# A change to a kernel

A Trainium2 kernel in Tile for eight cores. Each change is traced through the code before it is run; then its result is given, and at the end why.

## The inputs

From the reference program:

~~~python
D_MODEL = 1024
BATCH = 1
SEQ = 512
DEPTH = 2
N_EVEN = (DEPTH + 1) // 2
N_ODD = DEPTH // 2
D_A = D_MODEL // 2
D_B = D_MODEL // 2
CONV_A = 31
CONV_B = 3
D_IN_EVEN = 2 * D_A + 3 * D_B
D_RNN = D_MODEL
RNN_BLOCK = 256
RNN_HEADS = D_RNN // RNN_BLOCK
CONV_C = 4
LRU_C = 8.0
N_EXPERTS = 16
N_EXPERT_GROUPS = 4
EXPERTS_PER_GROUP = N_EXPERTS // N_EXPERT_GROUPS
TOP_K = 2
D_EXPERT = D_MODEL
MOE_BLOCK = 128
LN_EPS = 1e-5
ALPHA = (2.0 * DEPTH) ** 0.25
BETA = (8.0 * DEPTH) ** -0.25
kernel_name = "hybrid_conformer_shortconv_rglru_grouped_moe_deepnorm"
_drawn_inputs = setup_float32
def setup_float32(seed: int = 0) -> dict:
    key = jax.random.key(0)
    ks = jax.random.split(key, 26)
    nrm = lambda k, shape, s: jax.random.normal(k, shape, jnp.float32) * s
    a0 = jax.random.uniform(ks[19], (N_ODD, D_RNN), jnp.float32, 0.9, 0.999)
    s0 = a0 ** (1.0 / LRU_C)
    lam = jnp.log(s0) - jnp.log1p(-s0)
    return {
        "x": nrm(ks[0], (BATCH, SEQ, D_MODEL), 1.0),
        "ln1_g": 1.0 + nrm(ks[1], (DEPTH, D_MODEL), 0.02),
        "ln1_b": nrm(ks[2], (DEPTH, D_MODEL), 0.02),
        "ln2_g": 1.0 + nrm(ks[3], (DEPTH, D_MODEL), 0.02),
        "ln2_b": nrm(ks[4], (DEPTH, D_MODEL), 0.02),
        "even_w_in": nrm(ks[5], (N_EVEN, D_MODEL, D_IN_EVEN), D_MODEL ** -0.5),
        "even_a_dw": nrm(ks[6], (N_EVEN, CONV_A, D_A), CONV_A ** -0.5),
        "even_a_dw_b": nrm(ks[7], (N_EVEN, D_A), 0.02),
        "even_a_ln_g": 1.0 + nrm(ks[8], (N_EVEN, D_A), 0.02),
        "even_a_ln_b": nrm(ks[9], (N_EVEN, D_A), 0.02),
        "even_b_dw": nrm(ks[10], (N_EVEN, CONV_B, D_B), CONV_B ** -0.5),
        "even_w_out": nrm(ks[11], (N_EVEN, D_A + D_B, D_MODEL), BETA * (D_A + D_B) ** -0.5),
        "odd_w_in": nrm(ks[12], (N_ODD, D_MODEL, 2 * D_RNN), D_MODEL ** -0.5),
        "odd_c_dw": nrm(ks[13], (N_ODD, CONV_C, D_RNN), CONV_C ** -0.5),
        "odd_c_dw_b": nrm(ks[14], (N_ODD, D_RNN), 0.02),
        "odd_w_gate_a": nrm(ks[15], (N_ODD, RNN_HEADS, RNN_BLOCK, RNN_BLOCK), RNN_BLOCK ** -0.5),
        "odd_b_gate_a": nrm(ks[16], (N_ODD, RNN_HEADS, RNN_BLOCK), 0.02),
        "odd_w_gate_x": nrm(ks[17], (N_ODD, RNN_HEADS, RNN_BLOCK, RNN_BLOCK), RNN_BLOCK ** -0.5),
        "odd_b_gate_x": nrm(ks[18], (N_ODD, RNN_HEADS, RNN_BLOCK), 0.02),
        "odd_lam": lam,
        "odd_w_out": nrm(ks[20], (N_ODD, D_RNN, D_MODEL), BETA * D_RNN ** -0.5),
        "w_router": nrm(ks[21], (D_MODEL, N_EXPERTS), D_MODEL ** -0.5),
        "b_router": nrm(ks[22], (N_EXPERTS,), 0.01),
        "moe_w1": nrm(ks[23], (DEPTH, N_EXPERTS, D_MODEL, D_EXPERT), D_MODEL ** -0.5),
        "moe_w3": nrm(ks[24], (DEPTH, N_EXPERTS, D_MODEL, D_EXPERT), D_MODEL ** -0.5),
        "moe_w2": nrm(ks[25], (DEPTH, N_EXPERTS, D_EXPERT, D_MODEL), BETA * D_EXPERT ** -0.5),
    }
def setup_float32(seed=0):
    import zlib
    import numpy as np
    out = dict(_drawn_inputs(seed))
    spreads = {}
    factors = {'even_a_ln_g': 3.03, 'even_a_ln_b': 4.335, 'odd_b_gate_a': 32.962, 'odd_b_gate_x': 8.0}
    for name, (base, spread) in spreads.items():
        noise = np.random.default_rng([zlib.crc32(name.encode()), seed]).standard_normal(out[name].shape)
        drawn = base * np.exp(spread * noise) if base else spread * noise
        out[name] = __import__('jax').numpy.asarray(drawn.astype(out[name].dtype))
    for name, factor in factors.items():
        out[name] = (out[name] * factor).astype(out[name].dtype)
    return out
def setup_inputs():
    return {k: jnp.asarray(v).astype(jnp.bfloat16) for k, v in setup_float32(0).items()}
~~~

## The kernel

This version passes the check below.

~~~python
import numpy as np
import ml_dtypes
import concourse.bass as bass
from concourse import mybir
BF = mybir.dt.bfloat16
F32 = mybir.dt.float32
AF = mybir.ActivationFunctionType
ALU = mybir.AluOpType
AX = mybir.AxisListType
GROUP = [list(range(8))]
ALPHA = float((2.0 * 2) ** 0.25)
EPS = 1e-5
P = 128
CAP = 128
IN_W = 289
W0 = 67
OWN = 64
def input_shard_spec():
    c = ("core_a", "core_b", "hbm")
    g = ("core_a", "core_b")
    return {
        "even_a_dw": (None, None, g),
        "even_a_dw_b": (None, g),
        "even_b_dw": (None, None, g),
        "moe_w1": (None, c, None, None),
        "moe_w3": (None, c, None, None),
        "moe_w2": (None, c, None, None),
    }
def _tables():
    eye = np.eye(P, dtype=np.float32)
    tri = (np.arange(P)[:, None] < np.arange(P)[None, :]).astype(np.float32)
    iota = np.broadcast_to(np.arange(P, dtype=np.float32)[None, :], (P, P))
    one = np.ones((P, P), np.float32)
    consts = np.concatenate([eye, 0.5 * eye, one, one / 1024.0, one / 512.0, tri, iota], axis=1)
    core = np.zeros((8, P, 16), np.float32)
    for c in range(8):
        core[c, :, 9] = c % 2
        if c > 0:
            core[c, :, c - 1] = 1.0
            core[c, :, 8] = 1.0
    bf = ml_dtypes.bfloat16
    block = np.zeros((24, 24, 64), np.float32)
    for r in range(24):
        block[r, r, :] = 1.0
    return consts.astype(bf), block.reshape(24, 1536).astype(bf), core.reshape(8 * P, 16)
def kernel(tc, ins, outs):
    from contextlib import ExitStack
    nc = tc.nc
    with ExitStack() as ctx:
        ctx.enter_context(tc.manual_schedule())
        _body(ctx, tc, nc, ins, outs[0])
def _body(ctx, tc, nc, ins, out):
    pool = ctx.enter_context(tc.sbuf_pool(name="one", bufs=1))
    wpool = ctx.enter_context(tc.sbuf_pool(name="w", bufs=11))
    fpool = ctx.enter_context(tc.sbuf_pool(name="f", bufs=12))
    bpool = ctx.enter_context(tc.sbuf_pool(name="b", bufs=7))
    spool = ctx.enter_context(tc.sbuf_pool(name="s", bufs=2))
    pspool = ctx.enter_context(tc.psum_pool(name="ps", bufs=4))
    fxpool = ctx.enter_context(tc.psum_pool(name="fx", bufs=1))
    fx = [fxpool.tile([P, 512], F32, name="fx%d" % i) for i in range(4)]
    for i in range(4):
        nc.vector.memset(fx[i][:], 0.0)
    def ps(shape=(P, 512), dt=F32):
        return pspool.tile(list(shape), dt, tag="ps", name="ps")
    def ft(shape=(P, 8, W0), dt=F32):
        return fpool.tile(list(shape), dt, tag="f", name="ft")
    def bt(shape=(P, 8, W0)):
        return bpool.tile(list(shape), BF, tag="b", name="bt")
    def small(shape, dt=F32, tag=None):
        return spool.tile(list(shape), dt, tag=tag or "s%d" % int(np.prod(shape[1:])), name="sm")
    def bc(ap, shape, axis=1):
        return ap.unsqueeze(axis).to_broadcast(list(shape))
    consts_np, block_np, core_np = _tables()
    consts_d = nc.inline_tensor(consts_np, name="consts_tab")
    block_d = nc.inline_tensor(block_np, name="block_tab")
    core_d = nc.inline_tensor(core_np, name="core_tab")
    x = ins["x"]
    xw_all = wpool.tile([P, 4, 1024], BF, tag="w", name="xw")
    xw, xw2 = xw_all[:, 0:3], xw_all[:, 3]
    winA = wpool.tile([P, 4, 8, P], BF, tag="w", name="winA")
    diagA = wpool.tile([P, 31, P], BF, tag="w", name="diagA")
    xT = wpool.tile([P, 8, IN_W], BF, tag="w", name="xT")
    winB = spool.tile([P, 8, P], BF, tag="mine", name="winB")
    coret = pool.tile([P, 16], F32, name="coret")
    consts = pool.tile([P, 7 * P], BF, name="consts")
    prm = pool.tile([P, P], BF, name="prm")
    adw = pool.tile([P, P], BF, name="adw")
    nc.sync.dma_start(out=adw[0:31, :], in_=ins["even_a_dw"][0])
    nc.scalar.dma_start(out=consts[:], in_=consts_d[:, :])
    ident, half, ones, ones1k, ones512, tri, iota = (consts[:, i * P:(i + 1) * P] for i in range(7))
    nc.sync.dma_start(out=adw[31:34, :], in_=ins["even_b_dw"][0])
    nc.sync.dma_start(out=adw[34:35, :], in_=ins["even_a_dw_b"][:, :])
    sp_pid = nc.sync.partition_id()
    sp_g, sp_h = sp_pid // 2, sp_pid % 2
    act_pid = nc.scalar.partition_id()
    dve_pid = nc.vector.partition_id()
    dve_h, own_h = dve_pid % 2, dve_pid // 4
    wo0 = [wpool.tile([P, 8, 512], BF, tag="w", name="wo0%d" % h) for h in range(2)]
    wo0_d = ins["even_w_out"][0].rearrange("(k p) n -> p k n", p=P)
    nc.sync.dma_start(out=wo0[0][:, 0:3], in_=wo0_d[:, 0:3, 0:512])
    nc.sync.dma_start(out=xw[:, 1, :], in_=x[0, bass.ds(sp_h * 256, P), :])
    nc.sync.dma_start(out=xw[:, 2, :], in_=x[0, bass.ds(sp_h * 256 + P, P), :])
    nc.sync.dma_start(out=xw[64:128, 0, :], in_=x[0, bass.ds(((sp_h + 1) % 2) * 256 + 192, 64), :])
    nc.scalar.dma_start(out=coret[:], in_=core_d[bass.ds(act_pid * P, P), :])
    win0 = ins["even_w_in"][0].rearrange("(k p) n -> p k n", p=P)
    wsec = {}
    for i, (nm, c0) in enumerate((("ag", 512), ("av", 0), ("bc", 1536), ("bx", 2048), ("bb", 1024))):
        wsec[nm] = winA[:, i] if i < 4 else winB[:]
        nc.sync.dma_start(out=wsec[nm], in_=win0[:, :, bass.ds(sp_g * P + c0, P)])
    nc.sync.dma_start(out=xw2[64:128, :], in_=x[0, bass.ds(sp_pid * 64, 64), :])
    nc.sync.dma_start(out=xw2[0:64, :], in_=x[0, bass.ds(((sp_pid + 7) % 8) * 64, 64), :])
    row = 0
    prow = {}
    for nm in ("even_a_ln_g", "even_a_ln_b", "ln1_g", "ln1_b", "ln2_g", "ln2_b", "odd_lam"):
        n = int(np.prod(ins[nm].shape)) // P
        prow[nm] = row
        nc.gpsimd.dma_start(out=prm[row:row + n, :], in_=ins[nm][:, :].rearrange("l (k p) -> (l k) p", p=P))
        row += n
    prow["odd_c_dw"] = row
    nc.gpsimd.dma_start(out=prm[row:row + 32, :], in_=ins["odd_c_dw"][0].rearrange("t (k p) -> (t k) p", p=P))
    row += 32
    wr = pool.tile([P, 8, 16], BF, name="wr")
    nc.gpsimd.dma_start(out=wr[:], in_=ins["w_router"][:, :].rearrange("(k p) n -> p k n", p=P))
    brow = pool.tile([P, 16], BF, name="brow")
    nc.vector.memset(brow[:], 0.0)
    nc.gpsimd.dma_start(out=brow[0:1, :], in_=ins["b_router"][:].rearrange("(o n) -> o n", o=1))
    bias8 = pool.tile([24, P], BF, name="bias8")
    nc.gpsimd.dma_start(out=bias8[0:8, :], in_=ins["odd_c_dw_b"][:, :].rearrange("o (k p) -> (o k) p", p=P))
    nc.gpsimd.dma_start(out=bias8[8:16, :], in_=ins["odd_b_gate_a"][0].rearrange("h (k p) -> (h k) p", p=P))
    nc.gpsimd.dma_start(out=bias8[16:24, :], in_=ins["odd_b_gate_x"][0].rearrange("h (k p) -> (h k) p", p=P))
    block = pool.tile([24, 1536], BF, name="block")
    nc.gpsimd.dma_start(out=block[:], in_=block_d[:, :])
    epst = pool.tile([P, 2], F32, name="epst")
    nc.vector.memset(epst[:, 0:1], EPS)
    nc.vector.memset(epst[:, 1:2], 1e-30)
    dmy = pool.tile([P, 2], F32, name="dmy")
    nc.vector.memset(dmy[:], 1.0)
    def table(fn):
        nc.scalar.activation(dmy[:, 0:1], dmy[:, 1:2], fn)
    def warm(n):
        for _ in range(n):
            nc.tensor.matmul(fx[3][:, 0:P], lhsT=ident, rhs=ident, start=True, stop=True)
    table(AF.Tanh)
    NSLOT = 11
    pending = []
    state = {"free": NSLOT, "tiles": {}}
    def plan(key, src, c0):
        pending.append((key, src, c0))
    def pump(n, gate=False):
        for _ in range(min(n, len(pending))):
            key, src, c0 = pending.pop(0)
            state["free"] -= 1
            assert state["free"] >= 0
            if src is None:
                t = wpool.tile([P, 16, 256], BF, tag="w", name="wg")
                for o in (0, 8):
                    if gate:
                        nc.gpsimd.memset(t[0:1, o, 0:1], 0.0)
                nc.sync.dma_start(out=t[:, 0:8, :], in_=ins["odd_w_gate_a"][0].rearrange("h (k p) j -> p (h k) j", p=P))
                nc.sync.dma_start(out=t[:, 8:16, :], in_=ins["odd_w_gate_x"][0].rearrange("h (k p) j -> p (h k) j", p=P))
            else:
                t = wpool.tile([P, 8, 512], BF, tag="w", name="wt")
                if gate:
                    nc.gpsimd.memset(t[0:1, 0, 0:1], 0.0)
                nc.sync.dma_start(out=t[:], in_=src.rearrange("(k p) n -> p k n", p=P)[:, :, c0:c0 + 512])
            state["tiles"][key] = t
    def wget(key):
        return state["tiles"][key]
    def wfree(n):
        state["free"] += n
    def plan_moe(l):
        for e in range(2):
            w1, w3, w2 = (ins[n][l, e] for n in ("moe_w1", "moe_w3", "moe_w2"))
            for h in range(2):
                plan((l, e, "w1", h), w1, h * 512)
                plan((l, e, "w3", h), w3, h * 512)
            for h in range(2):
                plan((l, e, "w2", h), w2, h * 512)
    state["free"] -= 6
    nc.sync.dma_start(out=wo0[0][:, 3:8], in_=wo0_d[:, 3:8, 0:512])
    nc.sync.dma_start(out=wo0[1][:], in_=wo0_d[:, :, 512:1024])
    for h in range(2):
        state["tiles"][("wo0", h)] = wo0[h]
    plan_moe(0)
    win1 = ins["odd_w_in"][0]
    for h in range(2):
        plan(("wx", h), win1, 1024 + h * 512)
    plan("wg", None, 0)
    for h in range(2):
        plan(("wy", h), win1, h * 512)
    for h in range(2):
        plan(("wo1", h), ins["odd_w_out"][0], h * 512)
    plan_moe(1)
    prmT = pool.tile([P, P], F32, name="prmT")
    adwT = pool.tile([P, 35], F32, name="adwT")
    pt = ps((P, 35))
    nc.tensor.matmul(pt[:], lhsT=adw[0:35, :], rhs=ident[0:35, 0:35], start=True, stop=True)
    nc.vector.tensor_copy(adwT[:], pt[:])
    diagB = pool.tile([P, 3, P], BF, name="diagB")
    for k in range(3):
        nc.vector.tensor_scalar(diagB[:, k, :], ident, scalar1=adwT[:, 31 + k:32 + k], scalar2=None, op0=ALU.mult)
    identm = pool.tile([P, P], BF, name="identm")
    for k in range(31):
        col = adwT[:, k:k + 1]
        if k % 3 == 2:
            nc.scalar.activation(diagA[:, k, :], half, AF.Copy, scale=col)
        else:
            nc.vector.tensor_scalar(diagA[:, k, :], half, scalar1=col, scalar2=None, op0=ALU.mult)
    nc.vector.tensor_scalar(identm[:], ident, scalar1=coret[:, 9:10], scalar2=None, op0=ALU.mult)
    def pcol(nm, i):
        return prmT[:, prow[nm] + i:prow[nm] + i + 1]
    def load_prmT():
        pt2 = ps((P, row))
        nc.tensor.matmul(pt2[:], lhsT=prm[0:row, :], rhs=ident[0:row, 0:row], start=True, stop=True)
        nc.vector.tensor_copy(prmT[:, 0:row], pt2[:])
    diagC = pool.tile([P, 32, P], BF, name="diagC")
    def build_diagC():
        for i in range(32):
            nc.gpsimd.tensor_scalar(diagC[:, i, :], ident, scalar1=pcol("odd_c_dw", i), scalar2=None, op0=ALU.mult)
    spl = pool.tile([P, 8], F32, name="spl")
    def softplus():
        lamc = prmT[:, prow["odd_lam"]:prow["odd_lam"] + 8]
        s0, s1 = small((P, 8), tag="sp0"), small((P, 8), tag="sp1")
        nc.vector.tensor_scalar(s0[:], lamc, scalar1=-1.0, scalar2=None, op0=ALU.mult)
        nc.vector.tensor_tensor(s1[:], s0[:], lamc, op=ALU.max)
        nc.vector.tensor_scalar(s0[:], s0[:], scalar1=0.0, scalar2=None, op0=ALU.max)
        nc.scalar.activation(s1[:], s1[:], AF.Exp, scale=-1.0)
        nc.scalar.activation(s1[:], s1[:], AF.Ln, bias=1.0)
        nc.vector.tensor_tensor(spl[:], s0[:], s1[:], op=ALU.add)
        nc.vector.tensor_scalar(spl[:], spl[:], scalar1=-4.0, scalar2=None, op0=ALU.mult)
    def stats_tail(pm, n):
        mean = small((P, n), tag="st0")
        nc.vector.tensor_copy(mean[:], pm[:, 0, :])
        msq = small((P, n), tag="st1")
        nc.vector.tensor_tensor(msq[:], mean[:], mean[:], op=ALU.mult)
        var = small((P, n), tag="st2")
        nc.vector.scalar_tensor_tensor(var[:], in0=pm[:, 1, :], scalar=EPS, in1=msq[:], op0=ALU.add, op1=ALU.subtract)
        rstd = small((P, n), tag="st4")
        nc.scalar.activation(rstd[:], var[:], AF.Abs_reciprocal_sqrt)
        return mean, rstd
    def normalize(z, y, pm, nk, n):
        mean, rstd = stats_tail(pm, n)
        nc.vector.tensor_tensor(z[:], y[:], bc(mean[:], (P, nk, n)), op=ALU.subtract)
        return rstd
    def layer_norm(xb, halves, off, n, poff, g, b, l, then, dt=F32, after=lambda h, o: None):
        y, ysq, ybf = ft((P, 8, n)), bt((P, 8, n)), bt((P, 8, n))
        pm = ps((P, 2, n))
        sls = [slice(h * 4, h * 4 + 4) for h in range(2)]
        warm(8)
        for h, sl in enumerate(sls):
            nc.vector.scalar_tensor_tensor(y[:, sl, :], in0=xb[:, sl, off:off + n], scalar=ALPHA,
                                           in1=halves[h][:, :, poff:poff + n], op0=ALU.mult, op1=ALU.add)
            nc.scalar.activation(ysq[:, sl, :], y[:, sl, :], AF.Square)
            nc.vector.tensor_copy(ybf[:, sl, :], y[:, sl, :])
        for r, src in enumerate((ybf, ysq)):
            for k in range(8):
                nc.tensor.matmul(pm[:, r, :], lhsT=ones1k, rhs=src[:, k, :], start=(k == 0), stop=(k == 7))
        warm(48)
        z, o = ft((P, 8, n)), ft((P, 8, n), dt)
        rstd = normalize(z, y, pm, 8, n)
        then()
        for h, sl in enumerate(sls):
            nc.vector.tensor_tensor(z[:, sl, :], z[:, sl, :], bc(rstd[:], (P, 4, n)), op=ALU.mult)
            for k in range(h * 4, h * 4 + 4):
                gg, bb = pcol(g, l * 8 + k), pcol(b, l * 8 + k)
                if k in (0, 1, 4):
                    nc.scalar.activation(o[:, k, :], z[:, k, :], AF.Identity, scale=gg, bias=bb)
                else:
                    nc.vector.tensor_scalar(o[:, k, :], z[:, k, :], scalar1=gg, scalar2=bb, op0=ALU.mult, op1=ALU.add)
            after(h, o)
        return o
    every = pool.tile([P, 4, 1024], BF, name="every")
    everyg = pool.tile([P, 4, 16], BF, name="everyg")
    AGPAT = "R (p a) f -> S (R p) a f"
    AGSZ = {"p": 16, "a": 4}
    wrf = pool.tile([P, 8, 16], F32, name="wrf")
    def to_tokens(src_bf, off):
        pt = ps((64, 1024), BF)
        for k in range(8):
            nc.tensor.transpose(pt[:, k * P:(k + 1) * P], src_bf[:, k, off:off + 64], ident)
        return pt
    def route_logits(xf, off):
        pl = ps((64, 16))
        for k in range(8):
            nc.tensor.matmul(pl[:], lhsT=xf[:, k, off:off + 64], rhs=wrf[:, k, :], start=(k == 0), stop=False)
        nc.tensor.matmul(pl[:], lhsT=ones[:, 0:64], rhs=brow[:], start=False, stop=True)
        return pl
    def route(pl):
        nmx = small((64, 1), tag="r1")
        nc.vector.tensor_reduce(nmx[:], pl[:], axis=AX.X, op=ALU.max, negate=True)
        e = small((64, 4, 4), tag="r16a")
        nc.scalar.activation(e[:].rearrange("p a b -> p (a b)"), pl[:], AF.Exp, bias=nmx[:])
        m1 = small((64, 4), tag="r4a")
        nc.vector.tensor_reduce(m1[:], e[:], axis=AX.X, op=ALU.max)
        eq = small((64, 4, 4), tag="r16b")
        m1b = bc(m1[:], (64, 4, 4), 2)
        nc.vector.tensor_tensor(eq[:], e[:], m1b, op=ALU.is_equal)
        e2 = small((64, 4, 4), tag="r16c")
        nc.vector.scalar_tensor_tensor(e2[:], in0=eq[:], scalar=-4.0, in1=e[:], op0=ALU.mult, op1=ALU.add)
        m2 = small((64, 4), tag="r4b")
        nc.vector.tensor_reduce(m2[:], e2[:], axis=AX.X, op=ALU.max)
        gs = small((64, 4), tag="r4c")
        nc.vector.tensor_tensor(gs[:], m1[:], m2[:], op=ALU.add)
        gm = small((64, 1), tag="r1b")
        nc.vector.tensor_reduce(gm[:], gs[:], axis=AX.X, op=ALU.max)
        rg = small((64, 1), tag="r1c")
        nc.vector.reciprocal(rg[:], gm[:])
        gsel = small((64, 4), tag="r4d")
        nc.vector.tensor_scalar(gsel[:], gs[:], scalar1=gm[:], scalar2=rg[:], op0=ALU.is_equal, op1=ALU.mult)
        ge = small((64, 4, 4), tag="r16d")
        nc.vector.tensor_tensor(ge[:], e[:], bc(m2[:], (64, 4, 4), 2), op=ALU.is_ge)
        nc.vector.tensor_tensor(ge[:], ge[:], e[:], op=ALU.mult)
        gmine = small((64, 16), BF, tag="gm")
        nc.vector.tensor_tensor(gmine[:].rearrange("p (a b) -> p a b", a=4), ge[:], bc(gsel[:], (64, 4, 4), 2), op=ALU.mult)
        return gmine
    def gather_tokens(xf, off, npump):
        pl = route_logits(xf, off)
        hi = bt((P, 8, 64))
        for h in range(2):
            nc.vector.tensor_copy(hi[:, h * 4:h * 4 + 4, :], xf[:, h * 4:h * 4 + 4, off:off + 64])
        pt = to_tokens(hi, 0)
        gmine = route(pl)
        warm(65)
        mine = small((64, 1024), BF, tag="mine")
        nc.scalar.copy(mine[:, 0:512], pt[:, 0:512])
        nc.scalar.copy(mine[:, 512:1024], pt[:, 512:1024])
        if off:
            softplus()
        table(AF.Silu)
        with tc.collective(replica_groups=GROUP, shared_outs=[every[:], everyg[:]], sems=2) as cc:
            s0, s1 = cc.sems
            i1 = cc.remote_dma_broadcast_einops(everyg[:], gmine[:], remote_sem=s1, repeat=AGPAT, sizes=AGSZ)
            i0 = cc.remote_dma_broadcast_einops(every[:], mine[:], remote_sem=s0, repeat=AGPAT, sizes=AGSZ)
            pump(npump, True)
            cc.wait_inc(s1, i1, acquire=[everyg[:]])
            cc.wait_inc(s0, i0, acquire=[every[:]])
    a2a_src = pool.tile([P, 2, 8, 4, W0], BF, name="a2a_src")
    a2a_dst = pool.tile([P, 2, 8, 4 * W0], BF, name="a2a_dst")
    nc.gpsimd.memset(a2a_src[:, :, 0], 0.0)
    def moe(l, npump):
        g2 = small((P, 4, 2), tag="g2")
        nc.vector.tensor_copy(g2[:], everyg[:, :, bass.ds(dve_pid * 2, 2)])
        m2 = small((P, 4, 2), BF, tag="m2")
        mf = small((P, 4, 2), tag="mf")
        nc.vector.tensor_scalar(mf[:], g2[:], scalar1=0.0, scalar2=None, op0=ALU.is_gt)
        nc.vector.tensor_copy(m2[:], mf[:])
        pp = ps((P, 4, 2))
        pn = ps((P, 2))
        for a in range(4):
            nc.tensor.matmul(pn[:], lhsT=ones, rhs=m2[:, a, :], start=(a == 0), stop=(a == 3))
        nc.tensor.matmul(pp[:], lhsT=tri, rhs=m2[:], start=True, stop=False)
        for s in (1, 2, 3):
            nc.tensor.matmul(pp[:, s:4, :], lhsT=ones, rhs=m2[:, 0:4 - s, :], start=False, stop=(s == 3))
        cnt = small((P, 2), mybir.dt.int32, tag="cnt")
        nc.vector.tensor_scalar(cnt[:], pn[:], scalar1=8.0, scalar2=float(CAP), op0=ALU.max, op1=ALU.min)
        pos = small((P, 4, 2), tag="pos")
        nc.vector.scalar_tensor_tensor(pos[:], in0=pp[:], scalar=1.0, in1=mf[:], op0=ALU.add, op1=ALU.mult)
        nc.vector.tensor_scalar(pos[:], pos[:], scalar1=-1.0, scalar2=None, op0=ALU.add)
        gbf = small((P, 4, 2), BF, tag="gbf")
        nc.vector.tensor_copy(gbf[:], g2[:])
        pms = []
        for e in range(2):
            pm = small((P, 4, CAP), BF, tag="pm")
            nc.vector.tensor_tensor(pm[:], bc(iota[:, 0:CAP], (P, 4, CAP)), bc(pos[:, :, e], (P, 4, CAP), 2), op=ALU.is_equal)
            pms.append(pm)
        xgs, pts, ys, gsls = [], [], [], []
        nreg = [nc.tensor.shape_register(e) for e in range(2)]
        for e in range(2):
            n_e = nc.tensor.value_load(cnt[0:1, e:e + 1], min_val=8, max_val=CAP)
            nc.tensor.move_shape([nreg[e]], [[(1, n_e)]])
            if e == 0:
                warm(10)
            pm = pms[e]
            xg = bt((P, 8, CAP))
            for h in range(2):
                pg = fx[2 * e + h][:].rearrange("p (k t) -> p k t", t=CAP)
                for k in range(4):
                    for a in range(4):
                        nc.tensor.matmul(pg[:, k, :].shape_from_register(nreg[e]), lhsT=every[:, a, (h * 4 + k) * P:(h * 4 + k + 1) * P],
                                         rhs=pm[:, a, :].shape_from_register(nreg[e]), start=(a == 0), stop=(a == 3))
                if h == 0:
                    nc.vector.tensor_copy(xg[:, 0:4, :], pg)
                else:
                    nc.scalar.copy(xg[:, 4:8, :], pg)
            xgs.append(xg)
        for e in range(2):
            pm = pms[e]
            ptp = ps((P, 4, P), BF)
            for a in range(4):
                nc.tensor.transpose(ptp[:, a, :], pm[:, a, :], ident)
            pt = small((P, P, 4), BF, tag="pt")
            nc.vector.tensor_copy(pt[:].rearrange("s q a -> s a q"), ptp[:])
            pts.append(pt)
            pgt = ps((P, 1))
            for a in range(4):
                nc.tensor.matmul(pgt[:], lhsT=pm[:, a, :], rhs=gbf[:, a, e:e + 1], start=(a == 0), stop=(a == 3))
            gsl = small((P, 1), tag="gsl")
            nc.vector.tensor_copy(gsl[:], pgt[:])
            gsls.append(gsl)
        for e in range(2):
            xg, gsl = xgs[e], gsls[e]
            hT = bt((P, 8, CAP))
            for h in range(2):
                p1, p3 = (fx[2 * h + i][:].rearrange("p (j t) -> p j t", t=CAP) for i in range(2))
                for pt_, wt in ((p1, wget((l, e, "w1", h))), (p3, wget((l, e, "w3", h)))):
                    for j in range(4):
                        for k in range(8):
                            nc.tensor.matmul(pt_[:, j, :].shape_from_register(nreg[e]), lhsT=wt[:, k, j * P:(j + 1) * P],
                                             rhs=xg[:, k, :].shape_from_register(nreg[e]),
                                             start=(k == 0), stop=(k == 7))
                wfree(2)
                pump(npump.get((e, h), 0))
                sl = ft((P, 4, CAP))
                nc.scalar.activation(sl[:], p1, AF.Silu)
                nc.vector.tensor_tensor(hT[:, h * 4:h * 4 + 4, :], sl[:], p3, op=ALU.mult)
            if e == 1:
                table(AF.Abs_reciprocal_sqrt)
            y = small((P, 1024), BF, tag="y")
            pys = [ps((P, 512)), ps((P, 512))]
            for kk in range(2):
                for h in range(2):
                    for k in range(kk * 4, kk * 4 + 4):
                        nc.tensor.matmul(pys[h][:], lhsT=hT[:, k, :], rhs=wget((l, e, "w2", h))[:, k, :], start=(k == 0), stop=(k == 7))
            wfree(2)
            nc.vector.tensor_scalar(y[:, 0:512], pys[0][:], scalar1=gsl[:], scalar2=None, op0=ALU.mult)
            nc.scalar.activation(y[:, 512:1024], pys[1][:], AF.Copy, scale=gsl[:])
            ys.append(y)
        pcs = {}
        def combine(k, e):
            if e == 0:
                pcs[k] = fx[k] if k < 4 else ps((P, 512))
            nc.tensor.matmul(pcs[k][:], lhsT=ys[e][:, k * P:(k + 1) * P], rhs=pts[e][:].rearrange("s q a -> s (q a)"),
                             start=(e == 0), stop=(e == 1))
        for k in range(4):
            combine(k, 0)
        for h in range(2):
            for k in range(h * 4, h * 4 + 4):
                if h:
                    combine(k, 0)
                combine(k, 1)
                pv = pcs[k][:].rearrange("p (s t) -> p s t", t=64)
                if k % 2 == 0:
                    nc.vector.tensor_copy(a2a_src[:, h, :, k - h * 4, 3:W0], pv)
                else:
                    nc.scalar.copy(a2a_src[:, h, :, k - h * 4, 3:W0], pv)
            if l == 0:
                nc.vector.tensor_copy(a2a_src[:, h, 1:8, :, 0:3], a2a_src[:, h, 0:7, :, 64:67])
        with tc.collective(replica_groups=GROUP, shared_outs=[a2a_dst[:]], sems=2) as cc:
            incs = [cc.remote_dma_broadcast_einops(a2a_dst[:, h], a2a_src[:, h].rearrange("p s k t -> p s (k t)"),
                                                   remote_sem=cc.sems[h], rearrange="R p S f -> S p R f") for h in range(2)]
            pump(npump.get("sum", 0), True)
            for h in range(2):
                cc.wait_inc(cc.sems[h], incs[h], acquire=[a2a_dst[:, h]])
        warm(48)
        halves = []
        for h in range(2):
            pr = ps((P, 4, W0))
            for r in range(8):
                nc.tensor.matmul(pr[:], lhsT=ident, rhs=a2a_dst[:, h, r, :].rearrange("p (k t) -> p k t", t=W0),
                                 start=(r == 0), stop=(r == 7))
            halves.append(pr)
        return halves
    warm(30)
    for k in range(8):
        px = ps((P, IN_W))
        for i, c0, n, rhs in ((1, 33, P, ident), (2, 33 + P, P, ident), (0, 0, 33, identm[:, 95:128])):
            nc.tensor.matmul(px[:, c0:c0 + n], lhsT=xw[64 * (i == 0):P, i, k * P:(k + 1) * P], rhs=rhs[64 * (i == 0):P, :], start=True, stop=True)
        if k % 2 == 0:
            nc.vector.tensor_copy(xT[:, k, :], px[:])
        else:
            nc.scalar.copy(xT[:, k, :], px[:])
    def section(nm):
        pu = ps((P, IN_W))
        for k in range(8):
            nc.tensor.matmul(pu[:], lhsT=wsec[nm][:, k, :], rhs=xT[:, k, :], start=(k == 0), stop=(k == 7))
        return pu
    def windows(ap2d, off):
        v = ap2d[:, off:off + W0]
        return bass.AP(v.tensor, v.offset, [list(v.ap[0]), [64, 4], [1, W0]])
    m_src = [pool.tile([P, 8, W0], BF, name="m_src%d" % i) for i in range(2)]
    m_dst = [pool.tile([P, 8, W0], BF, name="m_dst%d" % i) for i in range(2)]
    for i in range(2):
        nc.gpsimd.memset(m_src[i][:], 0.0)
    mine_ = bass.ds(dve_h * 4, 4)
    pag = section("ag")
    tg = ft((P, IN_W))
    nc.scalar.activation(tg[:], pag[:], AF.Tanh, scale=0.5)
    table(AF.Abs_reciprocal_sqrt)
    pav = section("av")
    a2 = pool.tile([P, IN_W], BF, name="a2")
    nc.vector.scalar_tensor_tensor(a2[:], in0=tg[:], scalar=1.0, in1=pav[:], op0=ALU.add, op1=ALU.mult)
    pbc = section("bc")
    bcs = ft((P, IN_W))
    nc.scalar.copy(bcs[:], pbc[:])
    load_prmT()
    nc.vector.tensor_copy(wrf[:], wr[:])
    pa = ps((P, 4, W0))
    for k in range(31):
        nc.tensor.matmul(pa[:], lhsT=diagA[:, k, :], rhs=windows(a2, k), start=(k == 0), stop=(k == 30))
    nc.vector.tensor_scalar(m_src[0][:, mine_, :], pa[:], scalar1=adwT[:, 34:35], scalar2=None, op0=ALU.add)
    pbx = section("bx")
    bp = pool.tile([P, IN_W], BF, name="bp")
    nc.vector.tensor_tensor(bp[:], bcs[:], pbx[:], op=ALU.mult)
    pbb = section("bb")
    bbs = ft((P, IN_W))
    nc.scalar.copy(bbs[:], pbb[:])
    pcb = ps((P, 4, W0))
    for k in range(3):
        nc.tensor.matmul(pcb[:], lhsT=diagB[:, k, :], rhs=windows(bp, 28 + k), start=(k == 0), stop=(k == 2))
    def received(i):
        return m_dst[i][:].rearrange("p (g h) t -> p h g t", h=2)[:, bass.ds(own_h, 1)].rearrange("p o g t -> p (o g) t")
    araw = bt((P, 4, W0))
    wfree(4)
    with tc.collective(replica_groups=GROUP, shared_outs=[m[:] for m in m_dst], sems=2) as cc:
        for i in range(2):
            if i == 1:
                nc.vector.tensor_copy(araw[:], received(0))
                nc.vector.tensor_tensor(m_src[1][:, mine_, :], pcb[:], windows(bbs, 30), op=ALU.mult)
            inc = cc.remote_dma_broadcast_einops(m_dst[i][:], m_src[i][:], remote_sem=cc.sems[i], rearrange="R p S f -> S p R f")
            pump((1, 5)[i], True)
            cc.wait_inc(cc.sems[i], inc, acquire=[m_dst[i][:]])
    build_diagC()
    cat = pool.tile([P, 8, W0], BF, name="cat")
    asq = bt((P, 4, W0))
    nc.scalar.activation(asq[:], araw[:], AF.Square)
    warm(20)
    pm = ps((P, 2, W0))
    for r, src in enumerate((araw, asq)):
        for k in range(4):
            nc.tensor.matmul(pm[:, r, :], lhsT=ones512, rhs=src[:, k, :], start=(k == 0), stop=(k == 3))
    xo = pool.tile([P, 8, W0], BF, name="xo")
    pxo = [ps((P, 4, W0)) for _ in range(2)]
    for kk in range(8):
        nc.tensor.matmul(pxo[kk // 4][:, kk % 4, :], lhsT=xw2[:, kk * P:(kk + 1) * P], rhs=ident[:, 61:128], start=True, stop=True)
    za = ft((P, 4, W0))
    rstd = normalize(za, araw, pm, 4, W0)
    table(AF.Silu)
    nc.vector.tensor_tensor(za[:], za[:], bc(rstd[:], (P, 4, W0)), op=ALU.mult)
    for j in range(4):
        nc.scalar.activation(cat[:, j, :], za[:, j, :], AF.Silu, scale=pcol("even_a_ln_g", j), bias=pcol("even_a_ln_b", j))
    table(AF.Abs_reciprocal_sqrt)
    for h in range(2):
        nc.scalar.copy(xo[:, h * 4:h * 4 + 4, :], pxo[h][:])
    nc.vector.tensor_copy(cat[:, 4:8, :], received(1))
    halves = [ps((P, 4, W0)), ps((P, 4, W0))]
    for i, k in enumerate((4, 5, 6, 7, 0, 1, 2, 3)):
        for jj in range(8):
            h, j = jj // 4, jj % 4
            nc.tensor.matmul(halves[h][:, j, :], lhsT=wget(("wo0", h))[:, k, j * P:(j + 1) * P], rhs=cat[:, k, :],
                             start=(i == 0 and j == 0), stop=(i == 7 and j == 3), skip_group_check=True)
        if i == 3:
            warm(20)
    wfree(2)
    x1 = layer_norm(xo, halves, 0, W0, 0, "ln1_g", "ln1_b", 0, lambda: table(AF.Exp))
    gather_tokens(x1, 3, 5)
    halves = moe(0, {(0, 0): 2, (0, 1): 1, "sum": 8})
    x2 = layer_norm(x1, halves, 0, W0, 0, "ln2_g", "ln2_b", 0, lambda: table(AF.Tanh))
    x2b = bt((P, 8, W0))
    for h in range(2):
        sl = slice(h * 4, h * 4 + 4)
        nc.vector.tensor_copy(x2b[:, sl, 3:W0], x2[:, sl, 3:W0])
        nc.vector.tensor_scalar(x2b[:, sl, 0:3], x2[:, sl, 0:3], scalar1=coret[:, 8:9], scalar2=None, op0=ALU.mult)
    HS = (P, 4, OWN)
    xr, xcb = bt((P, 8, W0)), bt((P, 8, OWN))
    xcf, la, av, th, ix, bv, hl, ac, gl, y2 = (ft((P, 8, OWN)) for _ in range(10))
    a0 = pool.tile([P, 8, OWN], F32, name="a0")
    nc.gpsimd.memset(a0[:], 0.0)
    py = fx[0][:].rearrange("p (k t) -> p k t", t=OWN)
    cmine = pool.tile([P, 16], F32, name="cmine")
    fl = "p k t -> p (k t)"
    def project(h):
        pu = ps((P, 4, W0))
        for j in range(4):
            for k in range(8):
                nc.tensor.matmul(pu[:, j, :], lhsT=wget(("wx", h))[:, k, j * P:(j + 1) * P], rhs=x2b[:, k, :], start=(k == 0), stop=(k == 7))
        wfree(1)
        nc.scalar.copy(xr[:, h * 4:h * 4 + 4, :], pu[:])
    def bias(pt, t, h):
        nc.tensor.matmul(pt[:].rearrange("p j t -> p (j t)"), lhsT=bias8[:], rhs=block[:, t * 512 + h * 256:t * 512 + h * 256 + 256],
                         start=True, stop=False, skip_group_check=True)
    def conv(h):
        sl = slice(h * 4, h * 4 + 4)
        pc = ps(HS)
        bias(pc, 0, h)
        for j in range(4):
            jj = h * 4 + j
            for k in range(4):
                nc.tensor.matmul(pc[:, j, :], lhsT=diagC[:, k * 8 + jj, :], rhs=xr[:, jj, k:k + OWN], start=False, stop=(j == 3 and k == 3),
                                 skip_group_check=True)
        nc.vector.tensor_copy(xcb[:, sl, :], pc[:])
        nc.scalar.copy(xcf[:, sl, :], pc[:])
    def gates(h):
        out_ = []
        for gi in range(2):
            pg = ps(HS)
            bias(pg, gi + 1, h)
            for hd in range(2):
                for jt in range(2):
                    j = hd * 2 + jt
                    for kt in range(2):
                        c = h * 4 + hd * 2 + kt
                        nc.tensor.matmul(pg[:, j, :], lhsT=wget("wg")[:, gi * 8 + c, jt * P:(jt + 1) * P], rhs=xcb[:, c, :],
                                         start=False, stop=(j == 3 and kt == 1), skip_group_check=True)
            out_.append(pg)
        return out_
    def branch_y(h):
        for j in range(4):
            for k in range(8):
                nc.tensor.matmul(py[:, h * 4 + j, :], lhsT=wget(("wy", h))[:, k, j * P:(j + 1) * P], rhs=x2b[:, k, 3:W0], start=(k == 0), stop=(k == 7))
        wfree(1)
    project(0)
    project(1)
    for h in range(2):
        conv(h)
    pgs = [gates(h) for h in range(2)]
    wfree(1)
    branch_y(0)
    branch_y(1)
    S = [slice(0, 4), slice(4, 8)]
    for h, sl in enumerate(S):
        nc.scalar.activation(th[:, sl, :], pgs[h][0][:], AF.Tanh, scale=0.5)
        nc.scalar.activation(ix[:, sl, :], pgs[h][1][:], AF.Tanh, scale=0.5)
        nc.vector.scalar_tensor_tensor(la[:, sl, :], in0=th[:, sl, :], scalar=1.0, in1=bc(spl[:, sl], HS, 2), op0=ALU.add, op1=ALU.mult)
        nc.vector.scalar_tensor_tensor(ix[:, sl, :], in0=ix[:, sl, :], scalar=1.0, in1=xcf[:, sl, :], op0=ALU.add, op1=ALU.mult)
    for h, sl in enumerate(S):
        nc.scalar.activation(th[:, sl, :], la[:, sl, :], AF.Tanh, scale=-0.5)
        nc.scalar.activation(av[:, sl, :], la[:, sl, :], AF.Exp)
    table(AF.Sqrt)
    for h, sl in enumerate(S):
        nc.scalar.activation(th[:, sl, :], th[:, sl, :], AF.Sqrt, scale=0.25, bias=epst[:, 1:2])
        nc.vector.scalar_tensor_tensor(ix[:, sl, :], in0=av[:, sl, :], scalar=1.0, in1=ix[:, sl, :], op0=ALU.add, op1=ALU.mult)
        nc.vector.tensor_copy(a0[:, sl, 0:1], av[:, sl, 0:1])
        nc.vector.memset(av[:, sl, 0:1], 0.0)
        nc.vector.tensor_tensor_scan(ac[:, sl, :].rearrange(fl), av[:, sl, :].rearrange(fl), a0[:, sl, :].rearrange(fl), initial=0.0,
                                     op0=ALU.mult, op1=ALU.add)
        nc.vector.tensor_copy(cmine[:, h * 4:h * 4 + 4], ac[:, sl, OWN - 1])
    nc.scalar.activation(y2[:], py, AF.Square)
    table(AF.Tanh)
    for h, sl in enumerate(S):
        nc.vector.tensor_tensor(bv[:, sl, :], ix[:, sl, :], th[:, sl, :], op=ALU.mult)
        nc.vector.tensor_tensor_scan(hl[:, sl, :].rearrange(fl), av[:, sl, :].rearrange(fl), bv[:, sl, :].rearrange(fl), initial=0.0,
                                     op0=ALU.mult, op1=ALU.add)
        nc.vector.tensor_copy(cmine[:, 8 + h * 4:12 + h * 4], hl[:, sl, OWN - 1])
    nc.vector.tensor_scalar(y2[:], y2[:], scalar1=0.044715, scalar2=1.0, op0=ALU.mult, op1=ALU.add)
    nc.vector.tensor_tensor(y2[:], y2[:], py, op=ALU.mult)
    nc.scalar.activation(y2[:], y2[:], AF.Tanh, scale=0.7978845608028654)
    table(AF.Abs_reciprocal_sqrt)
    call = pool.tile([P, 8, 16], F32, name="call")
    with tc.collective(replica_groups=GROUP, shared_outs=[call[:]], sems=1) as cc:
        (s0_,) = cc.sems
        i0 = cc.remote_dma_broadcast_einops(call[:], cmine[:], remote_sem=s0_, repeat="R p f -> S p R f")
        pump(4, True)
        cc.wait_inc(s0_, i0, acquire=[call[:]])
    nc.vector.scalar_tensor_tensor(gl[:], in0=y2[:], scalar=1.0, in1=py, op0=ALU.add, op1=ALU.mult)
    nc.vector.scalar_tensor_tensor(hl[:], in0=gl[:], scalar=0.5, in1=hl[:], op0=ALU.mult, op1=ALU.mult)
    nc.vector.scalar_tensor_tensor(ac[:], in0=gl[:], scalar=0.5, in1=ac[:], op0=ALU.mult, op1=ALU.mult)
    ca, ch = small((P, 8, 8), tag="ca"), small((P, 8, 8), tag="ch")
    nc.vector.tensor_copy(ca[:].rearrange("p k r -> p r k"), call[:, :, 0:8])
    nc.vector.memset(ca[:, :, 0:1], 0.0)
    nc.vector.tensor_copy(ch[:].rearrange("p k r -> p r k"), call[:, :, 8:16])
    cs = small((P, 8, 8), tag="cs")
    nc.vector.tensor_tensor_scan(cs[:].rearrange(fl), ca[:].rearrange(fl), ch[:].rearrange(fl), initial=0.0, op0=ALU.mult, op1=ALU.add)
    nc.vector.tensor_tensor(cs[:], cs[:], bc(coret[:, 0:8], (P, 8, 8)), op=ALU.mult)
    hin = small((P, 8), tag="hin")
    nc.vector.tensor_reduce(hin[:], cs[:], axis=AX.X, op=ALU.add)
    ob = bt((P, 8, OWN))
    for k in range(8):
        nc.vector.scalar_tensor_tensor(ob[:, k, :], in0=ac[:, k, :], scalar=hin[:, k:k + 1], in1=hl[:, k, :], op0=ALU.mult, op1=ALU.add)
    warm(190)
    halves = [ps((P, 4, OWN)), ps((P, 4, OWN))]
    for k in range(8):
        for jj in range(8):
            h, j = jj // 4, jj % 4
            nc.tensor.matmul(halves[h][:, j, :], lhsT=wget(("wo1", h))[:, k, j * P:(j + 1) * P], rhs=ob[:, k, :],
                             start=(k == 0 and j == 0), stop=(k == 7 and j == 3), skip_group_check=True)
    wfree(2)
    x3 = layer_norm(x2, halves, 3, OWN, 0, "ln1_g", "ln1_b", 1, lambda: table(AF.Exp))
    gather_tokens(x3, 0, 3)
    halves = moe(1, {(0, 0): 2})
    mine = small((64, 1024), BF, tag="mine")
    def out_half(h, o):
        pt = ps((64, 512), BF)
        for k in range(4):
            nc.tensor.transpose(pt[:, k * P:(k + 1) * P], o[:, h * 4 + k, :], ident)
        nc.scalar.copy(mine[:, h * 512:h * 512 + 512], pt[:])
    layer_norm(x3, halves, 0, OWN, 3, "ln2_g", "ln2_b", 1, lambda: None, BF, out_half)
    fin = pool.tile([P, 2, 4, 512], BF, name="fin")
    with tc.collective(replica_groups=GROUP, shared_outs=[fin[:]], sems=2) as cc:
        incs = [cc.remote_dma_broadcast_einops(fin[:, h], mine[:, h * 512:(h + 1) * 512], remote_sem=cc.sems[h], repeat=AGPAT, sizes=AGSZ)
                for h in range(2)]
        for h in range(2):
            cc.wait_inc(cc.sems[h], incs[h], acquire=[fin[:, h]])
    for h, eng in enumerate((nc.sync, nc.scalar)):
        eng.dma_start(out=out[0].rearrange("(q a) f -> q a f", a=4)[:, :, h * 512:(h + 1) * 512], in_=fin[:, h])
~~~

## The check

Each version is built for the chip and then run in the instruction-level simulator with its race detector on. The run must end, and the outputs must be finite and agree with the reference within bounds. A version can fail by a data race, a semaphore race, a deadlock, NaN or inf, wrong values, a read of memory that it has not written, or a refusal by the build. The simulator fills memory that was never written with NaN and refuses most reads of bytes that still belong to an earlier tile. Tile gives a tile its slot at its first write; tiles of one tag take their slots in the order in which the code first writes them, while other ready work may be reordered; a deadlock over slots is found when the kernel is built.

## Change 1, to the kernel above

~~~diff
--- before.py
+++ after.py
@@ -55,6 +55,7 @@
     fpool = ctx.enter_context(tc.sbuf_pool(name="f", bufs=12))
     bpool = ctx.enter_context(tc.sbuf_pool(name="b", bufs=7))
     spool = ctx.enter_context(tc.sbuf_pool(name="s", bufs=2))
+    mpool = ctx.enter_context(tc.sbuf_pool(name="m", bufs=1))
     pspool = ctx.enter_context(tc.psum_pool(name="ps", bufs=4))
     fxpool = ctx.enter_context(tc.psum_pool(name="fx", bufs=1))
     fx = [fxpool.tile([P, 512], F32, name="fx%d" % i) for i in range(4)]
@@ -337,6 +338,56 @@
     a2a_src = pool.tile([P, 2, 8, 4, W0], BF, name="a2a_src")
     a2a_dst = pool.tile([P, 2, 8, 4 * W0], BF, name="a2a_dst")
     nc.gpsimd.memset(a2a_src[:, :, 0], 0.0)
+    def more_slots(l, e, c, pos, gbf):
+        w1, w3, w2 = (ins[n][l, e].rearrange("(k p) n -> p k n", p=P) for n in ("moe_w1", "moe_w3", "moe_w2"))
+        def mt(shape, dt=F32, tag=None):
+            return mpool.tile(list(shape), dt, tag=tag, name=tag)
+        def wtile(src, j):
+            t = mt((P, 8, P), BF, tag="mw")
+            nc.sync.dma_start(out=t[:], in_=src[:, :, j * P:(j + 1) * P])
+            return t
+        pc_ = mt((P, 4), tag="mpos")
+        nc.vector.tensor_scalar(pc_[:], pos[:, :, e], scalar1=-float(CAP * c), scalar2=None, op0=ALU.add)
+        pm = mt((P, 4, CAP), BF, tag="mpm")
+        nc.vector.tensor_tensor(pm[:], bc(iota[:, 0:CAP], (P, 4, CAP)), bc(pc_[:], (P, 4, CAP), 2), op=ALU.is_equal)
+        xg, hT = mt((P, 8, CAP), BF, tag="mxg"), mt((P, 8, CAP), BF, tag="mht")
+        for h in range(2):
+            pg = ps((P, 4, CAP))
+            for k in range(4):
+                for a in range(4):
+                    nc.tensor.matmul(pg[:, k, :], lhsT=every[:, a, (h * 4 + k) * P:(h * 4 + k + 1) * P], rhs=pm[:, a, :],
+                                     start=(a == 0), stop=(a == 3))
+            nc.vector.tensor_copy(xg[:, h * 4:h * 4 + 4, :], pg[:])
+        ptp = ps((P, 4, P), BF)
+        for a in range(4):
+            nc.tensor.transpose(ptp[:, a, :], pm[:, a, :], ident)
+        pt = mt((P, P, 4), BF, tag="mpt")
+        nc.vector.tensor_copy(pt[:].rearrange("s q a -> s a q"), ptp[:])
+        pgt = ps((P, 1))
+        for a in range(4):
+            nc.tensor.matmul(pgt[:], lhsT=pm[:, a, :], rhs=gbf[:, a, e:e + 1], start=(a == 0), stop=(a == 3))
+        gsl = mt((P, 1), tag="mgsl")
+        nc.vector.tensor_copy(gsl[:], pgt[:])
+        for j in range(8):
+            pf = ps((P, 2, CAP))
+            for i, src in enumerate((w1, w3)):
+                wt = wtile(src, j)
+                for k in range(8):
+                    nc.tensor.matmul(pf[:, i, :], lhsT=wt[:, k, :], rhs=xg[:, k, :], start=(k == 0), stop=(k == 7))
+            sl = mt((P, CAP), tag="msl")
+            nc.scalar.activation(sl[:], pf[:, 0, :], AF.Silu)
+            nc.vector.tensor_tensor(hT[:, j, :], sl[:], pf[:, 1, :], op=ALU.mult)
+        for j in range(8):
+            wt = wtile(w2, j)
+            py_ = ps((P, P))
+            for k in range(8):
+                nc.tensor.matmul(py_[:], lhsT=hT[:, k, :], rhs=wt[:, k, :], start=(k == 0), stop=(k == 7))
+            y = mt((P, P), BF, tag="my")
+            nc.vector.tensor_scalar(y[:], py_[:], scalar1=gsl[:], scalar2=None, op0=ALU.mult)
+            pc = ps((P, 512))
+            nc.tensor.matmul(pc[:], lhsT=y[:], rhs=pt[:].rearrange("s q a -> s (q a)"), start=True, stop=True)
+            dst = a2a_src[:, j // 4, :, j % 4, 3:W0]
+            nc.vector.tensor_tensor(dst, dst, pc[:].rearrange("p (s t) -> p s t", t=64), op=ALU.add)
     def moe(l, npump):
         g2 = small((P, 4, 2), tag="g2")
         nc.vector.tensor_copy(g2[:], everyg[:, :, bass.ds(dve_pid * 2, 2)])
@@ -353,6 +404,8 @@
             nc.tensor.matmul(pp[:, s:4, :], lhsT=ones, rhs=m2[:, 0:4 - s, :], start=False, stop=(s == 3))
         cnt = small((P, 2), mybir.dt.int32, tag="cnt")
         nc.vector.tensor_scalar(cnt[:], pn[:], scalar1=8.0, scalar2=float(CAP), op0=ALU.max, op1=ALU.min)
+        over = small((P, 1), mybir.dt.int32, tag="over")
+        nc.vector.tensor_reduce(over[:], pn[:], axis=AX.X, op=ALU.max)
         pos = small((P, 4, 2), tag="pos")
         nc.vector.scalar_tensor_tensor(pos[:], in0=pp[:], scalar=1.0, in1=mf[:], op0=ALU.add, op1=ALU.mult)
         nc.vector.tensor_scalar(pos[:], pos[:], scalar1=-1.0, scalar2=None, op0=ALU.add)
@@ -363,6 +416,7 @@
             pm = small((P, 4, CAP), BF, tag="pm")
             nc.vector.tensor_tensor(pm[:], bc(iota[:, 0:CAP], (P, 4, CAP)), bc(pos[:, :, e], (P, 4, CAP), 2), op=ALU.is_equal)
             pms.append(pm)
+        n_max = nc.values_load(over[0:1, 0:1], min_val=0, max_val=512)
         xgs, pts, ys, gsls = [], [], [], []
         nreg = [nc.tensor.shape_register(e) for e in range(2)]
         for e in range(2):
@@ -445,6 +499,13 @@
                     nc.scalar.copy(a2a_src[:, h, :, k - h * 4, 3:W0], pv)
             if l == 0:
                 nc.vector.tensor_copy(a2a_src[:, h, 1:8, :, 0:3], a2a_src[:, h, 0:7, :, 64:67])
+        with tc.If(n_max > CAP):
+            for e in range(2):
+                for c in range(1, 4):
+                    more_slots(l, e, c, pos, gbf)
+            if l == 0:
+                for h in range(2):
+                    nc.vector.tensor_copy(a2a_src[:, h, 1:8, :, 0:3], a2a_src[:, h, 0:7, :, 64:67])
         with tc.collective(replica_groups=GROUP, shared_outs=[a2a_dst[:]], sems=2) as cc:
             incs = [cc.remote_dma_broadcast_einops(a2a_dst[:, h], a2a_src[:, h].rearrange("p s k t -> p s (k t)"),
                                                    remote_sem=cc.sems[h], rearrange="R p S f -> S p R f") for h in range(2)]
@@ -684,8 +745,8 @@
             nc.tensor.transpose(pt[:, k * P:(k + 1) * P], o[:, h * 4 + k, :], ident)
         nc.scalar.copy(mine[:, h * 512:h * 512 + 512], pt[:])
     layer_norm(x3, halves, 0, OWN, 3, "ln2_g", "ln2_b", 1, lambda: None, BF, out_half)
-    fin = pool.tile([P, 2, 4, 512], BF, name="fin")
-    with tc.collective(replica_groups=GROUP, shared_outs=[fin[:]], sems=2) as cc:
+    fin = every[:].rearrange("p a f -> p (a f)").rearrange("p (h a f) -> p h a f", h=2, a=4)
+    with tc.collective(replica_groups=GROUP, shared_outs=[every[:]], sems=2) as cc:
         incs = [cc.remote_dma_broadcast_einops(fin[:, h], mine[:, h * 512:(h + 1) * 512], remote_sem=cc.sems[h], repeat=AGPAT, sizes=AGSZ)
                 for h in range(2)]
         for h in range(2):
~~~

### Trace

1. The diff, hunk by hunk.
 - A pool `mpool` with `bufs=1`.
 - A function `more_slots`: tags mpos, mpm, mxg, mht, mpt, mgsl, mw, msl, my; `ps` banks; SP weight loads; read-modify-write of `a2a_src`.
 - In `moe`: `over`, an int32 (P,1) reduced from `pn` in PSUM.
 - `n_max = nc.values_load(...)`, placed before the expert loops.
 - `with tc.If(n_max > CAP)` around six calls and a repeat of the halo copy, placed before the all-to-all.
 - `fin` becomes a view of `every`, and the final collective shares `every[:]`.

2. Space. Bytes per partition before: w 11*8192=90112; f 12*2144=25728; b 7*2048=14336. The s pool doubles its tags: mine 4096, y 4096, pm 2048, pt 2048, st 2144, ca/ch/cs 1536, routing 728, g2 to gbf 272, sp 128, hin 64, gsl 8, which is 17168. The `one` pool: consts 1792, block 3072, diagC 8192, every 8192, a2a_src and a2a_dst 8576 each, m_src and m_dst 4288, cat and xo 2144, a0 2048, a2 and bp 1156, diagB 768, fin 8192, and the remaining small tiles 3292: 60288. Total 207632.
 The change removes 8192 and adds 16+1024+2048+2048+1024+4+2048+512+256=8980, plus 8 for `over`. New total 208428. The Trainium skill gives about 208 KiB usable, so about 4,400 remain. Some sixty small tiles rounded up to 32 bytes cost well under that. With `fin` kept the sum would be 216620, over the limit, which explains the last hunk.

3. PSUM capacity. `pspool` has four banks and `fxpool` four, unchanged. Does anything hold a `ps` bank across the `If`? `pcs[4..7]` take four slots, and each is evacuated by the k=4..7 copies into `a2a_src` before the `If`. `pn`, `pp`, `ptp`, `pgt` and `pys` are read out earlier. In the branch each of `pg`, `ptp`, `pgt`, `pf`, `py_`, `pc` is read shortly after its group, so few are live together and no slot cycle exists.

4. Tags with one buffer. mw: trip j=0 loads w1 columns 0..127, eight matmuls read them, then the w3 load takes the slot after those reads; 24 loads per call go the same way. The w1 tile is not needed once its group is done. xg and hT have separate tags; hT is first written at j=0 and fully written at j=7, before the w2 loop reads k=0..7. pc_, pm, pt and gsl stay live only within a call, and the next call's first write has only finished readers to wait for. No reader comes after a later writer of its tag.

5. Accumulation bits. `pf[:, 0, :]` and `pf[:, 1, :]` share a bank. Does the second `start=(k == 0)` spoil the first? The Trainium skill's PSUM page says a first matmul clears bits over the bank, not data, and harms only a group still open. Group 0 has issued k=7 before group 1's k=0, and matmuls complete in program order. Data of group 0 stands. The four k groups of `pg` also run one after another.

6. Indices in the branch. `pos` is -1 for an unselected token and 0.. for a selected one. For c=1, slot 128 becomes 0 and 255 becomes 127; -1 becomes -129 and meets no iota entry. For c=3, 511 becomes 127. Rows 0..127 stay with the main path, since its iota also ends at 127, so no slot is counted twice. `pc` is (P,512) viewed as 8 by 64, and `dst` is (P,8,64). Operands: `tensor_tensor` takes SBUF `dst` and one PSUM input; `hT` takes SBUF `sl` and one PSUM input. Both are legal for the vector engine.

7. Halo columns. Main path copies 64:67 of rows 0..6 into 0:3 of rows 1..7 when l==0. The branch then adds into 3:67, so the halo would be stale; the second pair of `tensor_copy` lines closes that.

8. `over`. `pn` is (P,2), each column the count on every partition; max along X gives (P,1), at most 512, inside `max_val=512`. Reading PSUM from the vector engine and writing int32 to SBUF matches `cnt` in engine and dtypes. It is a reduction with a non-fp32 output, though by max, which rounds nothing: counts are integers. The printed lines do not show whether a builder check objects to int32 there; that remains a small doubt.

9. `n_max` and queue order. The load follows `over`, so every engine that takes the branch waits for routing. On SP, the pumps of the expert loop come after this load; the loads needed first, such as w1 and w3 of expert 0, were pumped earlier. Does `over` depend on anything SP issues after the load? It comes from `everyg`, whose arrival was awaited in `gather_tokens`. No cycle.

10. Divergent cores. `over` differs by core, so one core may take the branch and another not. The branch holds no collective and no `pump`, and `state` counts are untouched. All cores therefore reach the same all-to-all. A slower core only delays its peers.

11. Activation tables. `table(AF.Abs_reciprocal_sqrt)` runs before the `If`, and the branch uses Silu. The Trainium skill says the back end places a load ahead of each activation needing one, per block, so the following `stats_tail` has its set.

12. `fin` on `every`. The 4096 elements split as h=2, a=4, f=512, so `fin[:, h]` is (P,4,512) as before. Can a peer write `every` while this core still reads it? Readers are the gather matmuls and those in `more_slots`. Their results reach `a2a_src`, which this core sends in the all-to-all. A peer sends its final halves only after `layer_norm`, which needs both halves of that all-to-all from all eight cores. So the order runs: read here, xg, y, `a2a_src`, remote arrival, peer's wait, peer's send. The condition skipped only removes readers. `shared_outs=[every[:]]` also declares the whole target, and the two `acquire` views are disjoint column ranges covering it before the output DMAs.

13. Values when the branch is off. The main path is unchanged, so counts at or below 128 give the old result. When on, extra slots contribute what the reference has for them, rounded twice in bf16; the sums stay near the reference.

14. Weighing. No certain fault appears. The riskiest new access is the remote write into `every`, closed by `cc.wait_inc(cc.sems[h], incs[h], acquire=[a2a_dst[:, h]])` of the preceding all-to-all and the data chain behind it. Remaining doubts are the margin of about 4,400 bytes and the build's treatment of the int32 reduction and the conditional. A pass is forecast.

Verdict before the run: it passes the check (chance of passing: 74 in 100).

### Result

The version passed the check.

## Why change 1 passed

A near version deadlocked:

~~~text
concourse.bass_interp.DeadlockException: Deadlock detected!
Tile ft_1449 (needed by I-1391, BassTileConditionalBlock from kernel.py::499) is waiting for a slot of tag 'f' of pool 'f' (bufs=12); only 1 of that tag's slots is held (by ft_700), but this control-flow block can't start until as many are free as its body uses.
If the tiles on a line above must be live at the same time, raise bufs= for their tag or give some of them another tag.
Core 0, ins I-3650, InstRemoteDMABroadcastHostgenTriggerAnt from kernel.py::506 deadlocked waiting for instruction I-1391, BassTileConditionalBlock from kernel.py::499 to start in instruction I-3650
[cut]
~~~

From that version to this one (the hunks that bear on the fault; 3 others are left out):

~~~diff
--- before.py
+++ after.py
@@ -56,4 +56,5 @@
     bpool = ctx.enter_context(tc.sbuf_pool(name="b", bufs=7))
     spool = ctx.enter_context(tc.sbuf_pool(name="s", bufs=2))
+    mpool = ctx.enter_context(tc.sbuf_pool(name="m", bufs=1))
     pspool = ctx.enter_context(tc.psum_pool(name="ps", bufs=4))
     fxpool = ctx.enter_context(tc.psum_pool(name="fx", bufs=1))
@@ -340,13 +341,15 @@
     def more_slots(l, e, c, pos, gbf):
         w1, w3, w2 = (ins[n][l, e].rearrange("(k p) n -> p k n", p=P) for n in ("moe_w1", "moe_w3", "moe_w2"))
+        def mt(shape, dt=F32, tag=None):
+            return mpool.tile(list(shape), dt, tag=tag, name=tag)
         def wtile(src, j):
-            t = ft((P, 8, P), BF)
+            t = mt((P, 8, P), BF, tag="mw")
             nc.sync.dma_start(out=t[:], in_=src[:, :, j * P:(j + 1) * P])
             return t
-        pc_ = small((P, 4), tag="mpos")
+        pc_ = mt((P, 4), tag="mpos")
         nc.vector.tensor_scalar(pc_[:], pos[:, :, e], scalar1=-float(CAP * c), scalar2=None, op0=ALU.add)
-        pm = small((P, 4, CAP), BF, tag="pm")
+        pm = mt((P, 4, CAP), BF, tag="mpm")
         nc.vector.tensor_tensor(pm[:], bc(iota[:, 0:CAP], (P, 4, CAP)), bc(pc_[:], (P, 4, CAP), 2), op=ALU.is_equal)
-        xg, hT = bt((P, 8, CAP)), bt((P, 8, CAP))
+        xg, hT = mt((P, 8, CAP), BF, tag="mxg"), mt((P, 8, CAP), BF, tag="mht")
         for h in range(2):
             pg = ps((P, 4, CAP))
@@ -743,6 +746,6 @@
         nc.scalar.copy(mine[:, h * 512:h * 512 + 512], pt[:])
     layer_norm(x3, halves, 0, OWN, 3, "ln2_g", "ln2_b", 1, lambda: None, BF, out_half)
-    fin = pool.tile([P, 2, 4, 512], BF, name="fin")
-    with tc.collective(replica_groups=GROUP, shared_outs=[fin[:]], sems=2) as cc:
+    fin = every[:].rearrange("p a f -> p (a f)").rearrange("p (h a f) -> p h a f", h=2, a=4)
+    with tc.collective(replica_groups=GROUP, shared_outs=[every[:]], sems=2) as cc:
         incs = [cc.remote_dma_broadcast_einops(fin[:, h], mine[:, h * 512:(h + 1) * 512], remote_sem=cc.sems[h], repeat=AGPAT, sizes=AGSZ)
                 for h in range(2)]
~~~

The change could most easily have broken at `with tc.If(n_max > CAP):`. The near version's message states the deciding rule: a control-flow block cannot start until as many slots of a tag are free as its body uses.

There `wtile` wrote `t = ft((P, 8, P), BF)`. Six calls make 24 such tiles each, 144 in all, and the message refuses the block with only one slot held, by `ft_700`, so the body claims all 12 `f` slots. `ft_700` is likely `x1`, which `layer_norm(x1, halves, ...)` reads only after `moe`. `halves` comes from the all-to-all, whose send of `a2a_src` waits for the block. I-3650 waiting on I-1391 is one link of that cycle.

The passing version holds the same residual across the block, but `t = mt((P, 8, P), BF, tag="mw")` draws on `mpool`. No tile outside `more_slots` uses its tags, so nothing holds them when the block starts.

The body's other shared tag is `ps`, with four banks. All are free by then: `pcs[4..7]` are copied into `a2a_src` first, and the next `halves` are allocated after it.

`mpool` adds 8980 bytes. Making `fin` a view of `every` returns 8192, which keeps the sum at 208428 of about 212,800. The sum with a separate `fin` was not run.

On a chip. No chip run of this version is shown, and a pass in the simulator leaves that open.

The trace in hindsight. Steps 3 and 4 come closest. Step 3 asks whether a `ps` bank is held "across the `If`" and finds none; step 4 follows the one-buffer tags. Neither states the block's slot rule nor notes that `x1` holds an `f` slot through the branch, so private tags are never named as the protection. The risk ranked first, the view on `every`, is sound but is not where the near version broke.

Step 9 is false in "whose arrival was awaited in `gather_tokens`": `cc.wait_inc` there only declares the count, and the copy of `everyg` into `g2` waits. Its conclusion survives.

Step 2's sums recount exactly. The pass settles the doubts on space, the int32 reduction and the conditional. Whether the test took the branch is not shown.

To carry over. When a conditional body allocates tiles in Tile, check for each tag it uses that enough slots are free at the block's start, counting tiles live across it; tags private to the body avoid that conflict, if their bytes fit.
